# A change to a kernel

A Trainium2 kernel in Tile. Each change is traced through the code before it is run; then its result is given, and at the end why.

## The reference

~~~python
import math
import jax, jax.numpy as jnp
from jax import lax
import numpy as np
D_MODEL = 1024
BATCH = 1
SEQ = 512
DEPTH = 2
HEAD_DIM = 64
A_GROUPS = ((128, 1), (512, 4), (2048, 16))
A_HEADS_PER_GROUP = 4
A_HEADS = A_HEADS_PER_GROUP * len(A_GROUPS)
A_WIDTH = A_HEADS * HEAD_DIM
B_HEADS = D_MODEL // HEAD_DIM
B_WIDTH = B_HEADS * HEAD_DIM
N_A = DEPTH // 2
N_B = DEPTH - N_A
D_FF = 2816
CONV_W = 3
ROPE_DIM = HEAD_DIM // 4
ROPE_THETA = 500000.0
BLK = 128
EPS = 1e-6
NEG = -1e30
kernel_name = "yoco_dilated_fox_convffn_trunk"
def rms_norm(x, g):
    x32 = x.astype(jnp.float32)
    y = x32 * lax.rsqrt(jnp.mean(x32 * x32, axis=-1, keepdims=True) + EPS)
    return (y * g.astype(jnp.float32)).astype(x.dtype)
def rope_tables(T):
    pos = jnp.arange(T, dtype=jnp.float32)
    inv = ROPE_THETA ** (-jnp.arange(0, ROPE_DIM, 2, dtype=jnp.float32) / ROPE_DIM)
    ang = pos[:, None] * inv[None, :]
    return jnp.cos(ang), jnp.sin(ang)
def apply_rope(t, cos, sin):
    half = ROPE_DIM // 2
    c = cos[None, :, None, :].astype(t.dtype)
    s = sin[None, :, None, :].astype(t.dtype)
    x1 = t[..., :half]
    x2 = t[..., half:ROPE_DIM]
    return jnp.concatenate([x1 * c - x2 * s, x2 * c + x1 * s, t[..., ROPE_DIM:]], axis=-1)
def banded_attention(q, k, v, n_back):
    N, L, H, D = q.shape
    nb = L // BLK
    qb = q.reshape(N, nb, BLK, H, D)
    kb = k.reshape(N, nb, BLK, H, D)
    vb = v.reshape(N, nb, BLK, H, D)
    def with_prev(t):
        prev = jnp.pad(t[:, :-1], ((0, 0), (1, 0), (0, 0), (0, 0), (0, 0)))
        return jnp.concatenate([prev, t], axis=2)
    kc, vc = with_prev(kb), with_prev(vb)
    s = jnp.einsum('nbqhd,nbkhd->nbhqk', qb, kc).astype(jnp.float32) * (D ** -0.5)
    rel = (jnp.arange(BLK)[:, None] + BLK) - jnp.arange(2 * BLK)[None, :]
    band = (rel >= 0) & (rel <= n_back)
    has_prev = (jnp.arange(nb)[:, None, None] > 0) | (jnp.arange(2 * BLK)[None, None, :] >= BLK)
    mask = band[None] & has_prev
    s = jnp.where(mask[None, :, None], s, NEG)
    m = jnp.max(s, axis=-1, keepdims=True)
    p = jnp.exp(s - m)
    l = jnp.sum(p, axis=-1, keepdims=True)
    o = jnp.einsum('nbhqk,nbkhd->nbqhd', (p / l).astype(v.dtype), vc)
    lse = (m + jnp.log(l))[..., 0]
    return o.reshape(N, L, H, D), lse.transpose(0, 1, 3, 2).reshape(N, L, H)
def dilated_mixer(xn, w_qkv, w_o, cos, sin):
    B, T, _ = xn.shape
    qkv = xn @ w_qkv
    q, k, v = jnp.split(qkv, 3, axis=-1)
    q = apply_rope(q.reshape(B, T, A_HEADS, HEAD_DIM), cos, sin)
    k = apply_rope(k.reshape(B, T, A_HEADS, HEAD_DIM), cos, sin)
    v = v.reshape(B, T, A_HEADS, HEAD_DIM)
    G = A_HEADS_PER_GROUP
    outs, lses = [], []
    for g, (window, r) in enumerate(A_GROUPS):
        L = T // r
        Lp = -(-L // BLK) * BLK
        def gather(t):
            t = t[:, :, g * G:(g + 1) * G].reshape(B, L, r, G, HEAD_DIM)
            t = t.transpose(0, 2, 1, 3, 4).reshape(B * r, L, G, HEAD_DIM)
            return jnp.pad(t, ((0, 0), (0, Lp - L), (0, 0), (0, 0)))
        o, lse = banded_attention(gather(q), gather(k), gather(v), window // r)
        o = o[:, :L].reshape(B, r, L, G, HEAD_DIM).transpose(0, 2, 1, 3, 4).reshape(B, T, G, HEAD_DIM)
        lse = lse[:, :L].reshape(B, r, L, G).transpose(0, 2, 1, 3).reshape(B, T, G)
        outs.append(o)
        lses.append(lse)
    alpha = jax.nn.softmax(jnp.stack(lses, axis=0), axis=0)
    o = jnp.concatenate([outs[g] * alpha[g][..., None].astype(outs[g].dtype)
                         for g in range(len(A_GROUPS))], axis=2)
    return o.reshape(B, T, A_WIDTH) @ w_o
def fox_mixer(xn, w_q, w_o, k, v, c):
    B, T, _ = xn.shape
    q = (xn @ w_q).reshape(B, T, B_HEADS, HEAD_DIM)
    c_t = c.transpose(0, 2, 1)
    scale = HEAD_DIM ** -0.5
    outs = []
    for i in range(T // BLK):
        q0, q1 = i * BLK, (i + 1) * BLK
        s = jnp.einsum('bqhd,bkhd->bhqk', q[:, q0:q1], k[:, :q1]).astype(jnp.float32) * scale
        s = s + (c_t[:, :, q0:q1, None] - c_t[:, :, None, :q1])
        causal = jnp.arange(q0, q1)[:, None] >= jnp.arange(q1)[None, :]
        s = jnp.where(causal, s, NEG)
        p = jax.nn.softmax(s, axis=-1).astype(v.dtype)
        outs.append(jnp.einsum('bhqk,bkhd->bqhd', p, v[:, :q1]))
    o = jnp.concatenate(outs, axis=1)
    return o.reshape(B, T, B_WIDTH) @ w_o
def conv_ffn(xn, w_up, cw, cb, w_down):
    a = xn @ w_up
    T = a.shape[1]
    ap = jnp.pad(a, ((0, 0), (CONV_W - 1, 0), (0, 0)))
    a = sum(ap[:, j:j + T] * cw[j] for j in range(CONV_W)) + cb
    gate, val = jnp.split(a, 2, axis=-1)
    return (jax.nn.gelu(gate, approximate=True) * val) @ w_down
def setup_inputs(seed: int = 0) -> dict:
    key = jax.random.key(seed)
    ks = jax.random.split(key, 14)
    def nrm(k, shape, fan_in):
        return jax.random.normal(k, shape, jnp.float32) * fan_in ** -0.5
    return {
        "x": jax.random.normal(ks[0], (BATCH, SEQ, D_MODEL), jnp.float32),
        "norm_gains": 1.0 + 0.05 * jax.random.normal(ks[1], (DEPTH, 4, D_MODEL), jnp.float32),
        "w_qkv_a": nrm(ks[2], (N_A, D_MODEL, 3 * A_WIDTH), D_MODEL),
        "w_o_a": nrm(ks[3], (N_A, A_WIDTH, D_MODEL), A_WIDTH),
        "w_q_b": nrm(ks[4], (N_B, D_MODEL, B_WIDTH), D_MODEL),
        "w_o_b": nrm(ks[5], (N_B, B_WIDTH, D_MODEL), B_WIDTH),
        "kv_norm": 1.0 + 0.05 * jax.random.normal(ks[6], (D_MODEL,), jnp.float32),
        "w_kvf": nrm(ks[7], (D_MODEL, 2 * B_WIDTH + B_HEADS), D_MODEL),
        "b_f": 3.0 + 0.5 * jax.random.normal(ks[8], (B_HEADS,), jnp.float32),
        "w_up": nrm(ks[9], (DEPTH, D_MODEL, 2 * D_FF), D_MODEL),
        "conv_w": nrm(ks[10], (DEPTH, CONV_W, 2 * D_FF), CONV_W),
        "conv_b": 0.01 * jax.random.normal(ks[11], (DEPTH, 2 * D_FF), jnp.float32),
        "w_down": nrm(ks[12], (DEPTH, D_FF, D_MODEL), D_FF),
    }
def reference(x, norm_gains, w_qkv_a, w_o_a, w_q_b, w_o_b, kv_norm, w_kvf, b_f,
              w_up, conv_w, conv_b, w_down):
    B, T, _ = x.shape
    cos, sin = rope_tables(T)
    h = x
    k_sh = v_sh = c_sh = None
    for l in range(DEPTH):
        g = norm_gains[l]
        if l < N_A:
            mix = dilated_mixer(rms_norm(h, g[0]), w_qkv_a[l], w_o_a[l], cos, sin)
        else:
            if l == N_A:
                kvf = rms_norm(h, kv_norm) @ w_kvf
                k_sh = kvf[..., :B_WIDTH].reshape(B, T, B_HEADS, HEAD_DIM)
                v_sh = kvf[..., B_WIDTH:2 * B_WIDTH].reshape(B, T, B_HEADS, HEAD_DIM)
                log_f = jax.nn.log_sigmoid((kvf[..., 2 * B_WIDTH:] + b_f).astype(jnp.float32))
                c_sh = jnp.cumsum(log_f, axis=1)
            j = l - N_A
            mix = fox_mixer(rms_norm(h, g[0]), w_q_b[j], w_o_b[j], k_sh, v_sh, c_sh)
        h = h + rms_norm(mix, g[1])
        f = conv_ffn(rms_norm(h, g[2]), w_up[l], conv_w[l], conv_b[l], w_down[l])
        h = h + rms_norm(f, g[3])
    return h
_drawn_inputs = setup_inputs
def setup_inputs(seed=0):
    import zlib
    import numpy as np
    out = dict(_drawn_inputs(seed))
    spreads = {}
    factors = {'conv_b': 4.734}
    for name, (base, spread) in spreads.items():
        noise = np.random.default_rng([zlib.crc32(name.encode()), seed]).standard_normal(out[name].shape)
        drawn = base * np.exp(spread * noise) if base else spread * noise
        out[name] = __import__('jax').numpy.asarray(drawn.astype(out[name].dtype))
    for name, factor in factors.items():
        out[name] = (out[name] * factor).astype(out[name].dtype)
    return out
~~~

## The kernel

This version passes the check below. Parts that the changes do not touch are left out, as marked.

~~~python
from contextlib import ExitStack
import concourse.bass as bass
import concourse.tile as tile
from concourse import mybir
from concourse.masks import make_identity
from concourse._compat import with_exitstack
F32 = mybir.dt.float32
F32R = mybir.dt.float32r
BF16 = mybir.dt.bfloat16
AF = mybir.ActivationFunctionType
ALU = mybir.AluOpType
D = 1024
T = 512
NB = 4
KD = D // 128
HD = 64
DFF = 2816
NF = DFF // 128
EPS = 1e-6
# ... lines 20 to 26 stand in the diff
        self.ahead, self.ahead_dma = 4, 2
        self.raw, self.ready, self.half_done = {}, {}, []
        self.n_dma = self.n_split = self.n_get = 0
    def load(self, n):
        while self.n_dma < min(n, len(self.pieces)):
            raw = self.new_raw(self.n_dma)
            for dst, src in self.pieces[self.n_dma](raw):
                self.nc.sync.dma_start(dst, src)
            self.raw[self.n_dma] = raw
            self.n_dma += 1
    def high(self):
        if self.n_split < len(self.pieces):
            self.load(self.n_split + 1 + self.ahead_dma)
            raw, pair = self.raw.pop(self.n_split), self.new_pair()
            self.nc.scalar.copy(pair[:, 0], raw)
            self.half_done.append((raw, pair))
    def low(self):
        if self.half_done:
            raw, pair = self.half_done.pop()
            self.nc.vector.tensor_tensor(pair[:, 1], raw, pair[:, 0].bitcast(F32), ALU.subtract)
            self.ready[self.n_split] = (pair[:, 0], pair[:, 1])
            self.n_split += 1
    def take(self, k):
        self.load(self.n_split + k + self.ahead_dma)
        raws = [self.raw.pop(self.n_split + i) for i in range(k)]
        self.n_split += k
        return raws
    def high_added(self):
        self.load(self.n_split + 1 + self.ahead_dma)
        raw, pair = self.raw.pop(self.n_split), self.new_pair()
        self.nc.scalar.copy(pair[:, 0], raw)
        self.nc.scalar.activation(pair[:, 1], raw, AF.Copy, scale=-1.0)
        self.nc.gpsimd.dma_start(pair[:, 1], raw, accum_op=ALU.add)
        self.ready[self.n_split] = (pair[:, 0], pair[:, 1])
        self.n_split += 1
    def split(self, n):
        while self.n_split < min(n, len(self.pieces)):
            self.high()
            self.low()
    def get(self):
        self.n_get += 1
        self.split(self.n_get + self.ahead - 1)
        return self.ready.pop(self.n_get - 1)
@with_exitstack
def trunk_kernel(ctx, tc, x, norm_gains, w_qkv_a, w_o_a, w_q_b, w_o_b, kv_norm, w_kvf, b_f,
                 w_up, conv_w, conv_b, w_down, rope, out):
    nc = tc.nc
    act, dve, pool, pe, sp = nc.scalar, nc.vector, nc.gpsimd, nc.tensor, nc.sync
    cst = ctx.enter_context(tc.tile_pool(name="cst", bufs=1))
    p8 = ctx.enter_context(tc.tile_pool(name="p8", bufs=17))
    p4 = ctx.enter_context(tc.tile_pool(name="p4", bufs=9))
    p2 = ctx.enter_context(tc.tile_pool(name="p2", bufs=6))
    sml = ctx.enter_context(tc.tile_pool(name="sml", bufs=6))
    psp = ctx.enter_context(tc.tile_pool(name="psp", bufs=8, space=bass.MemoryType.PSUM))
    def t8(shape, dt=F32, name="t8"):
        return p8.tile(shape, dt, tag="t8", name=name)
    def t4(shape, dt=F32, name="t4"):
        return p4.tile(shape, dt, tag="t4", name=name)
    def t2(shape, dt=F32, name="t2"):
        return p2.tile(shape, dt, tag="t2", name=name)
    def bank(shape, name="bank"):
        return psp.tile(shape, F32, tag="ps", name=name)
    def small(n, name):
        return sml.tile([128, n], F32, tag=name, name=name)
    xv, outv = x[0], out[0]
    def cols(w, k0, nk, c0, nc_):
        return w[k0 * 128:(k0 + nk) * 128, c0:c0 + nc_].rearrange("(k p) c -> p k c", p=128)
    wqkv = w_qkv_a[0]
    pieces = []
    def add(f):
        pieces.append(f)
    for g in range(3):
        for s in range(4):
            def f(raw, g=g, s=s):
                v = raw.rearrange("p (k c) -> p k c", k=2)
                return [(v[:, :, 0:256], cols(wqkv, 2 * s, 2, g * 256, 256)),
                        (v[:, :, 256:512], cols(wqkv, 2 * s, 2, 768 + g * 256, 256))]
            add(f)
        if g == 0:
            for s in range(2):
                add(lambda raw, s=s: [(raw.rearrange("p (k c) -> p k c", k=4),
                                       cols(wqkv, 4 * s, 4, 1536, 256))])
    for s in range(4):
        add(lambda raw, s=s: [(raw.rearrange("p (k c) -> p k c", k=2), cols(wqkv, 2 * s, 2, 1792, 512))])
    def add_rows(w, chunks):
        for kc in chunks:
            add(lambda raw, kc=kc: [(raw, w[kc * 128:(kc + 1) * 128, :])])
    def add_cols(w, c):
        add(lambda raw, c=c: [(raw.rearrange("p (k c) -> p k c", k=8), cols(w, 0, 8, c, 128))])
    dT = [tc.dram_tile([ND, 128, 2048], F32, name=f"dT{l}") for l in range(2)]
    def add_ffn(l):
        for c in range(NF):
            add_cols(w_up[l], c * 128)
            add_cols(w_up[l], DFF + c * 128)
        for j in range(ND):
            add(lambda raw, j=j: [(raw[:, 0:512], w_down[l][j * 256:j * 256 + 128, 0:512]),
# ... lines 123 to 129 stand in the diff
        for s in range(4):
            add(lambda raw, hf=hf, s=s: [(raw.rearrange("p (k c) -> p k c", k=2),
                                          cols(w_kvf, 2 * s, 2, 1024 + hf * 512, 512))])
            if hf == 1 and s == 0:
                add_cols(w_q_b[0], 0)
        if hf == 0:
            for c in range(8):
                add_cols(w_kvf, c * 128)
    for c in range(1, 8):
        add_cols(w_q_b[0], c * 128)
    add_rows(w_o_b[0], range(8))
    add_ffn(1)
    early = []
    def new_raw(n):
        if n >= 6:
            return t4([128, 1024], name="wraw")
        if n % 2 == 0:
            early.append(t8([128, 2, 1024], name="wearly"))
        return early[-1][:, n % 2]
    W = Weights(nc, new_raw, lambda: t8([128, 2, 1024], F32R, name="w"), pieces)
    ctx.enter_context(tc.manual_schedule())
    h = cst.tile([128, NB, D], F32, name="h")
    def load_x(b):
        sp.dma_start(h[:, b, :], xv[b * 128:(b + 1) * 128, :])
    def load_gain(src, name):
        t = t4([128, D], name=name)
        sp.dma_start(t, bass.AP(tensor=src.tensor, offset=src.offset, ap=[[0, 128], [1, D]]))
        return t
    eps_t = cst.tile([128, 1], F32, name="eps_t")
    dve.memset(eps_t, EPS)
    g_row = t4([1, D], name="g_row")
    sp.dma_start(g_row, norm_gains[0:1, 0, :])
    ones = sml.tile([1, 128], F32R, tag="ones", name="ones", bufs=1)
    dve.memset(ones.bitcast(F32), 1.0)
    zero = t2([128, 512], BF16, name="zero")
    dve.memset(zero, 0.0)
    warm = bank([128, 512], name="warm")
    def warm_up(n):
        for i in range(n):
            pe.matmul(warm, zero[:, 0:128], zero, start=True, stop=True)
    load_x(0)
    W.load(2)
    load_x(1)
    W.load(3)
    load_x(2)
    W.load(4)
    rp = t4([128, 8, 32], name="rope")
    sp.dma_start(rp, rope)
    load_x(3)
    act.activation(sml.tile([128, 1], F32, tag="sd", name="warm"), eps_t, AF.Sqrt)
    ident = cst.tile([128, 128], F32, name="ident")
    make_identity(nc, ident)
    gr = t4([1, D], F32R, name="gain_h"), t4([1, D], F32R, name="gain_l")
    dve.tensor_copy(gr[0], g_row)
    dve.tensor_tensor(gr[1], g_row, gr[0].bitcast(F32), ALU.subtract)
    gain0 = [bank([128, 512], name="gain00") for _ in range(2)]
    warm_up(4)
    for part in range(2):
        for i in range(2):
            pe.matmul(gain0[i], ones, gr[part][:, i * 512:(i + 1) * 512], start=part == 0, stop=part == 1)
    warm_up(5)
    mask0 = cst.tile([128, 256], F32, name="mask0")
    mask2 = cst.tile([128, 128], F32, name="mask2")
    pool.memset(mask0, 0.0)
    pool.affine_select(mask0[:, 0:128], mask0[:, 0:128], pattern=[[1, 128]], compare_op=ALU.is_ge,
                       fill=NEG, base=0, channel_multiplier=-1)
    pool.affine_select(mask0[:, 128:256], mask0[:, 128:256], pattern=[[-1, 128]], compare_op=ALU.is_ge,
                       fill=NEG, base=0, channel_multiplier=1)
    same = cst.tile([128, 4], F32, name="same")
    dve.tensor_reduce(same, ident.rearrange("p (a c) -> p c a", c=4), axis=mybir.AxisListType.X, op=ALU.add)
    dve.tensor_scalar(same, same, -NEG, NEG, ALU.mult, ALU.add)
    dve.tensor_tensor(mask2.rearrange("p (a c) -> p a c", c=4),
                      mask0[:, 128:256].rearrange("p (a c) -> p a c", c=4),
                      same[:, None, :].to_broadcast([128, 32, 4]), ALU.add)
    def mm3(o, ah, al, bh, bl, first, last, shared=False):
        pe.matmul(o, ah, bh, start=first, stop=False, skip_group_check=shared)
        pe.matmul(o, ah, bl, start=False, stop=False, skip_group_check=shared)
# ... lines 207 to 267 left out
        for kc in range(KD):
# ... lines 269 to 271 left out
    class Proj:
# ... lines 273 to 279 left out
        def step(self, kc, b, hf, part=slice(0, 512)):
# ... lines 281 to 288 left out
        def both(self, kc, b):
            if (kc, b) not in self.done:
                self.done.add((kc, b))
                for hf in range(2):
                    self.step(kc, b, hf)
        def finish(self, bd, ahead, hook=None):
            n = self.KC - self.R
            if hook is None:
                for kc in range(self.begin, n):
                    for b in range(NB):
                        self.both(kc, b)
                    self.w[kc] = None
            else:
                self.weight(n - 1)
                for b in range(NB):
                    if b == 2:
                        hook()
                    for kc in range(n):
                        self.both(kc, b)
            for b in range(NB):
# ... lines 309 to 376 left out
    class Final:
        narrow = (NB - 1, 1)
        def __init__(self, gain_mix):
            self.mix = Mix(gain_mix)
        def out(self, b):
            self.mix.add(b, H2, lambda s: sp.dma_start(outv[b * 128:(b + 1) * 128, s], h[:, b, s]))
# ... lines 383 to 404 left out
    def load_conv(l):
        rows = t2([44, 4, 128], name="cv_rows")
        for j in range(3):
            sp.dma_start(rows[:, j, :], conv_w[l, j].rearrange("(c p) -> c p", p=128))
        sp.dma_start(rows[:, 3, :], conv_b[l].rearrange("(c p) -> c p", p=128))
# ... lines 410 to 417 left out
    def down_sums(pairs, place, queue, behind):
        live, n = [], len(pairs)
        for i in range(n + 1 + behind):
            if i < n:
                l, j = pairs[i]
                a, b = place()
                live.append((a, b))
                r = w_down[l][j * 256:j * 256 + 256, :].rearrange("(c p) d -> c p d", p=128)
                sp.dma_start(a, r[0])
                sp.dma_start(b[:, 0:512], r[1, :, 512:1024])
                sp.dma_start(b[:, 512:1024], r[1, :, 0:512])
            if 1 <= i <= n:
                a, b = live[i - 1]
                dve.tensor_tensor(a[:, 0:512], a[:, 512:1024], a[:, 0:512], ALU.subtract)
                dve.tensor_tensor(a[:, 512:1024], b[:, 0:512], a[:, 512:1024], ALU.subtract)
                dve.tensor_tensor(b[:, 0:512], b[:, 0:512], a[:, 0:512], ALU.subtract)
                dve.tensor_tensor(b[:, 512:1024], b[:, 512:1024], b[:, 0:512], ALU.subtract)
            i -= 1 + behind
            if i >= 0:
                l, j = pairs[i]
                for q, t in enumerate(live[i]):
                    queue.dma_start(dT[l][j, :, q * 1024:q * 1024 + 1024], t)
            yield
    def in_one():
        t = t8([128, 2, 1024], name="dsums")
        return t[:, 0], t[:, 1]
    def in_two():
        return [t4([128, 1024], name="dsums") for _ in range(2)]
    def ffn(l, bd, cp, nxt, ahead):
        hD = tc.dram_tile([NF, 128, T], F32, name="hD")
        hraw, hs, hc = {}, {}, {}
        def load_h(j):
            if j < NF // 2:
                hraw[j] = t4([128, 2, T], name="hraw")
                sp.dma_start(hraw[j], hD[2 * j:2 * j + 2].rearrange("c p t -> p c t"))
# ... lines 453 to 552 left out
        def pair_load(j):
            if j < ND:
                keep[j] = k = t8([128, 1536], name="dkeep")
                sp.dma_start(k[:, 0:512], hD[2 * j])
                sp.dma_start(k[:, 1024:1536], hD[2 * j + 1])
# ... lines 558 to 572 left out
        def load_t4(j):
            if j < ND:
                t4r[j] = t2([128, 512], name="dt4")
                sp.dma_start(t4r[j], dT[l][j, :, 1536:2048])
        def pair_two(j):
            r1, = W.take(1)
            load_t4(j + 1)
            k, r4 = keep.pop(j), t4r.pop(j)
            w, ac = (t8([128, 2, 1024], F32R, name="w") for _ in range(2))
            t4p = t4([128, 2, 512], F32R, name="wsum")
            act.copy(w[:, 0], r1)
            dve.tensor_tensor(k[:, s2_], k[:, a12], k[:, s2_], ALU.subtract)
            act.copy(t4p[:, 0], r4)
            act.copy(ac[:, 0, 0:768], k[:, 768:1536])
            dve.tensor_tensor(w[:, 1], r1, w[:, 0].bitcast(F32), ALU.subtract)
            dve.tensor_tensor(t4p[:, 1], r4, t4p[:, 0].bitcast(F32), ALU.subtract)
            dve.tensor_tensor(ac[:, 1, 0:768], k[:, 768:1536], ac[:, 0, 0:768].bitcast(F32), ALU.subtract)
            two[j] = ac, w, t4p
        db = {}
        def product_of(o, ac, q, w, c, bp, first):
            s = slice(q * 256 + bp * 128, q * 256 + bp * 128 + 128)
            mm3(o, ac[:, 0, s], ac[:, 1, s], w[:, 0, c], w[:, 1, c], first, False, True)
        def mul_one(j, bp):
            wa, wb, ac = one[j]
            for key, q, w, c in (((bp, 0), 0, wa, H[0]), ((bp, 1), 3, wb, H[1]),
                                 ((bp + 2, 0), 2, wb, H[0]), ((bp + 2, 1), 1, wa, H[1])):
                if j == 0:
                    db[key] = bank([128, 512], name="acc")
                product_of(db[key], ac, q, w, c, bp, j == 0)
        def combine_one(bp):
            a, b, c, d = db[bp, 0], db[bp, 1], db[bp + 2, 0], db[bp + 2, 1]
            p1, u, u3 = (t2([128, 512], name="dsum") for _ in range(3))
            act.copy(p1, a)
            dve.tensor_tensor(u, b, p1, ALU.add)
            dve.tensor_tensor(c, c, u, ALU.add)
            act.copy(u3, c)
            dve.tensor_tensor(b, d, u, ALU.add)
            dve.tensor_tensor(d, d, u3, ALU.add)
        def mul_two(j, bp):
            ac, w, t4p = two[j]
            product_of(db[bp, 0], ac, 1, w, H[0], bp, False)
            product_of(db[bp + 2, 0], ac, 2, t4p, H[0], bp, False)
            product_of(db[bp, 1], ac, 0, w, H[1], bp, False)
        def run(steps):
            for _ in steps:
                pass
        def down_pairs(po):
            n = 2 * ND
            pair_highs(3)
            for bp in range(2):
                for j in range(2):
                    mul_one(j, bp)
            for j in range(1, ND - 2):
                if j > 1:
                    mul_one(j, 0)
                    mul_one(j, 1)
                if j + 3 < ND:
                    pair_sums(j + 3)
                    pair_lows(j + 2)
                    pair_highs(j + 3)
                    if j + 3 == ND - 1:
                        load_h(ND)
                elif j + 3 == ND:
                    pair_lows(j + 2)
                if j == ND - 3:
                    W.high_added()
            W.high_added()
            prep(ND)
            load_t4(0)
            for bp in range(2):
                for j in (ND - 2, ND - 1):
                    mul_one(j, bp)
                combine_one(bp)
            one.clear()
            W.n_get += n
            pair_two(0)
            for bp in range(2):
                for kc in (n, n + 1):
                    for b in (bp, bp + 2):
# ... lines 652 to 671 stand in the diff
                    mul_two(j, bp)
                del two[j]
        def half_mm(o, w, x, s, start):
            for k in range(4):
                mm3(o, w[:, 0, k, :], w[:, 1, k, :], x[0][:, k, s], x[1][:, k, s], start and k == 0, k == 3, True)
        def up(w, o, kcs):
            wh, wl = (t.rearrange("p (k c) -> p k c", k=8) for t in w)
            for kc in kcs:
                bh, bl = xs(xT, kc, ALL)
                mm3(o, wh[:, kc, :], wl[:, kc, :], bh, bl, kc == 0, kc == KD - 1)
        base = W.n_get
        first = first_products(bd, 4)
        xT = bd.xT
        post(0, first[0:2])
        post(1, first[2:4])
        W.ahead = 1
        W.split(base + 8)
        extra = sums_in()
        begun = None
        before = None
        for c in range(2, NF):
            if c == NF - 4:
                pair_load(0)
            steps = weights(c + 2) if c + 2 < NF else iter(())
            banks = [bank([128, T], name="up") for _ in range(2)]
            if c in SEVEN:
                w = halves.pop(c)
                W.n_get += 2
                x11, x21, x22 = [(xT[0][i], xT[1][i], s) for i, s in ((0, LO), (1, LO), (1, HI))]
                o1, o2, o3, o4 = banks[0][:, LO], banks[0][:, HI], banks[1][:, LO], banks[1][:, HI]
                s1, s12, s17 = (t2([128, 256], name="csum") for _ in range(3))
                def prod(o, a, x, start=False):
                    half_mm(o, w[a], x[0:2], x[2], start)
                prod(o1, "A11", x11, True)
                prod(o2, "S2", (*XB, HI))
                prod(o3, "S3", (*XA, HI), True)
                product()
                bb = taps(*before)
                act.copy(s1, o1)
                next(steps)
                dve.tensor_tensor(s12, o2, s1, ALU.add)
                dve.tensor_tensor(s17, o3, s1, ALU.add)
                glu(before[0], bb)
                prod(o1, "A12", x21)
                prod(o2, "S1", (*XA, LO))
                prod(o3, "A22", (*XB, LO))
                next(steps)
                next(steps, None)
                dve.tensor_tensor(o4, o2, s17, ALU.add)
                begun = W.get(), bank([128, T], name="up")
                up(*begun, range(4))
                prod(o2, "S4", x22)
                next(steps, None)
                dve.tensor_tensor(o3, o3, s12, ALU.add)
                next(steps, None)
                dve.tensor_tensor(o2, o2, s1, ALU.add)
            else:
                for s in range(2):
                    if s == 0 and begun:
                        w, banks[0] = begun
                        up(*begun, range(4, KD))
                        begun = None
                    else:
                        up(W.get(), banks[s], range(KD))
                    if s == 0 and before:
                        post(*before, (lambda: pair_lows(0)) if c == NF - 1 else None)
                        if c >= NF - 2:
                            pair_highs(c - NF + 2)
                            pair_sums(c - NF + 3)
                    next(steps, None)
                    next(extra, None)
            run(steps)
            before = c, banks
            if c == NF - 3:
                pair_sums(0)
        post(*before, lambda: pair_lows(1))
# ... lines 748 to 752 left out
        po = Proj(NF, 4, get_act, 2 * ND, db)
        down_pairs(po)
        W.ahead = 4
        po.finish(nxt, ahead)
# ... lines 757 to 838 left out
    def stat_order():
        sd = tc.dram_tile([T, 8], F32, name="sd")
        sp.dma_start(sd.rearrange("(b p) c -> p b c", p=128), st0)
        sp.dma_start(st[:, 0], sd.rearrange("(l r) c -> l r c", r=4))
# ... lines 843 to 903 left out
                    kc == 0, kc == KD - 1)
            if b == 1:
                V[0] = t4([128, 4, 256], name="V0")
            if b % 2:
                act.copy(V[0][:, b - 1:b + 1, :], banks[b // 2])
                for f in between[b // 2]:
                    f()
    def later(f, *a):
        return lambda: f(*a)
    L = later
    W.ahead = 1
    ws, qk_banks = {}, {}
    def norm0(b):
        xn[b] = normed(b, rstd_h(b), gain0)
    def transpose0(b):
        transpose_in(b, xn.pop(b), xT)
    def qk0(b, *pieces):
        if b not in qk_banks:
            qk_banks[b] = bank([128, T], name="qk_ps")
        for s in pieces:
            if s not in ws:
                ws[s] = [t.rearrange("p (k c) -> p k c", k=2) for t in W.get()]
            wh, wl = ws[s]
            for k in range(2):
                kc = 2 * s + k
                ah, al = ax(0, b, kc)
                mm3(qk_banks[b], ah, al, wh[:, k, :], wl[:, k, :], kc == 0, kc == KD - 1)
    norm0(0)
    W.split(1)
    transpose0(0)
    W.split(2)
    qk0(0, 0)
    norm0(1)
    qk0(0, 1)
    W.split(3)
    transpose0(1)
    qk0(0, 2)
    norm0(2)
    qk0(1, 0)
    W.split(4)
    qk0(1, 1, 2)
    transpose0(2)
    qk0(0, 3)
    norm0(3)
    qk0(1, 3)
    qk_post(0, 0, qk_banks[0])
    qk_post(0, 1, qk_banks[1])
    reorder(0, 1)
    qk0(2, 0, 1)
    transpose0(3)
    qk0(2, 2, 3)
    W.split(5)
    qk_post(0, 2, qk_banks[2])
    qk0(3, 0, 1, 2, 3)
    W.ahead = 4
    W.split(6)
    qk_post(0, 3, qk_banks[3])
    reorder(2, 3)
    def wide_proj(g, name, post, between):
        banks = [bank([128, T], name=name) for _ in range(4)]
        for s in range(4):
            w = W.get()
            wh, wl = (t.rearrange("p (k c) -> p k c", k=2) for t in w)
            for b in range(4):
                for k in range(2):
                    kc = 2 * s + k
                    ah, al = ax(g, b, kc)
                    mm3(banks[b], ah, al, wh[:, k, :], wl[:, k, :], kc == 0, kc == KD - 1)
                if s == 3:
                    post(g, b, banks[b])
            for f in between[s]:
                f()
            next(down0, None)
    def v_post(g, b, o):
        if b == 0:
            for i in (1, 2):
                V[i] = t4([128, 4, 256], name=f"V{i}")
        act.copy(V[1][:, b, :], o[:, 0:256])
        dve.tensor_copy(V[2][:, b, :], o[:, 256:512])
    down0 = down_sums([(0, j) for j in range(ND)] + [(1, j) for j in range(3)], in_one, sp, 1)
    v_proj0([[L(qk_transpose, 0, 0), L(qk_transpose, 0, 1)],
             [L(qk_transpose, 0, 2), L(qk_transpose, 0, 3), L(scores, 0, 0), L(scores, 0, 1)]])
    wide_proj(1, "qk_ps", qk_post, [
        [L(p_transpose, 0, 0)],
        [L(scores, 0, 2), L(scores, 0, 3), L(p_transpose, 0, 1)],
        [L(p_transpose, 0, 2)],
        [stat_order, L(p_transpose, 0, 3)]])
    wide_proj(2, "qk_ps", qk_post, [
        [L(qk_transpose, 1, 0), L(qk_transpose, 1, 1)],
        [L(qk_transpose, 1, 2), L(scores, 1, 0), L(scores, 1, 1)],
        [L(qk_transpose, 1, 3), L(p_transpose, 1, 0)],
        [L(scores, 1, 2), L(scores, 1, 3), L(p_transpose, 1, 1)]])
    wide_proj(1, "v_ps", v_post, [
        [L(qk_transpose, 2, 0), L(qk_transpose, 2, 1), L(p_transpose, 1, 2)],
        [L(qk_transpose, 2, 2), L(qk_transpose, 2, 3), L(scores, 2, 0), L(scores, 2, 1), L(p_transpose, 1, 3)],
        [L(scores, 2, 2), L(scores, 2, 3), L(p_transpose, 2, 0)],
        [factors, L(p_transpose, 2, 1), L(p_transpose, 2, 2), L(p_transpose, 2, 3)]])
    for g in range(2):
        for pr in range(2):
            pv(g, pr)
    weigh(0, 0)
    weigh(0, 1)
    combine(0, 0)
    pv(2, 0)
    pv(2, 1)
    weigh(1, 0)
    combine(0, 1)
    weigh(1, 1)
    combine(1, 0)
    weigh(2, 0)
    combine(1, 1)
    weigh(2, 1)
    rows = load_conv(0)
    grow = t2([16, 128], name="g_rows")
    sp.dma_start(grow[0:8, :], kv_norm.rearrange("(k p) -> k p", p=128))
    sp.dma_start(grow[8:16, :], norm_gains[1, 0].rearrange("(k p) -> k p", p=128))
    gcol = sml.tile([128, 16], F32, tag="gcol", name="gcol", bufs=1)
    cp = []
    def late():
        combine(2, 0)
        combine(2, 1)
        cp.append(conv_columns(rows))
        pg = bank([128, 16], name="g_ps")
        pe.transpose(pg, grow, ident[:16, :16])
        dve.tensor_copy(gcol, pg)
    bd = Boundary(load_gain(norm_gains[0, 1], "gain01"), load_gain(norm_gains[0, 2], "gain02"), "xb")
    Proj(6, 4, lambda kc: (OT[kc // 2][:, 0, kc % 2, :], OT[kc // 2][:, 1, kc % 2, :])).finish(bd, 4, late)
    bd2 = SharedBoundary(load_gain(norm_gains[0, 3], "gain03"), gcol, "xk")
    ffn(0, bd, cp[0], bd2, 4)
    wf = t2([128, 8, 16], name="wf")
    sp.dma_start(wf, w_kvf[:, 2048:2064].rearrange("(k p) c -> p k c", p=128))
    wfh = sml.tile([128, 8, 16], F32R, tag="wfh", name="wfh", bufs=1)
    wfl = sml.tile([128, 8, 16], F32R, tag="wfl", name="wfl", bufs=1)
    dve.tensor_copy(wfh, wf)
    dve.tensor_tensor(wfl, wf, wfh.bitcast(F32), ALU.subtract)
    bfc = sml.tile([16, 1], F32, tag="bfc", name="bfc", bufs=1)
    sp.dma_start(bfc, b_f.rearrange("(p o) -> p o", o=1))
    kst = {}
    def halves(hh):
        own = slice(64 * hh, 64 * hh + 64)
        return own, slice(64 - 64 * hh, 128 - 64 * hh)
    def keys(c):
        o = bank([128, T], name="k_ps")
        feat_mm(W.get(), bd2.xT, o, ALL)
        if c % 2 == 0:
            kst[c // 2] = t8([128, 4, T], F32R, name=f"kst{c // 2}")
        ts = [kst[(2 * c + hh) // 4][:, (2 * c + hh) % 4, :] for hh in range(2)]
        for hh in range(2):
            own, _ = halves(hh)
            act.copy(ts[hh][own], o[own])
        for hh in range(2):
            own, other = halves(hh)
            dve.tensor_tensor(ts[hh][other], o[own], ts[hh][own].bitcast(F32), ALU.subtract)
    Vt = {}
    def values(banks, w, s, blocks):
        for b in blocks:
            for k in range(2):
                kc = 2 * s + k
                ah, al = xs(bd2.xT, kc, slice(b * 128, b * 128 + 128))
# ... lines 1063 to 1072 left out
    W.ahead = 1
    for sp_, blocks in ((0, (0, 1)), (2, (0, 1)), (0, (2,)), (2, (2,)), (0, (3,)), (2, (3,))):
# ... lines 1075 to 1077 left out
            for s in (sp_, sp_ + 1):
                values(banks, wv[s], s, (b,))
            if (sp_, b) == (2, 0):
                bd2.transpose(2)
        if (sp_, blocks) == (0, (2,)):
            bd2.transpose(3)
            W.ahead = 3
        if blocks[0] > 1:
            W.split(min(W.n_split + 1, W.n_get + W.ahead))
        if sp_ == 2 and blocks[-1] > 1:
            for bb in (blocks[0] - 2, blocks[0]):
                keep_values(0, bb, banks[bb])
    del wv
    cks = {}
    def load_ck(j):
        t = t4([128, 2, T], name="ck")
        s = cd[2 * j:2 * j + 2, :]
        sp.dma_start(t, bass.AP(tensor=s.tensor, offset=s.offset, ap=[[0, 128], [T, 2], [1, T]]))
        cks[j] = t
    qT = {}
    qps = {}
    def q_part(j, i):
        if j >= 8:
            return
        if i == 0:
            qps[j] = (bank([128, T], name="q_ps"), [t.rearrange("p (k c) -> p k c", k=8) for t in W.get()])
        o, (wh, wl) = qps[j]
        for kc in (2 * i, 2 * i + 1):
            bh, bl = xs(xTq, kc, ALL)
            mm3(o, wh[:, kc, :], wl[:, kc, :], bh, bl, kc == 0, kc == KD - 1)
    def q_high(j):
        if j >= 8:
            return
        o = qps[j][0]
        qT[j] = t = t8([128, 2, 2, T], F32R, name="qst")
        for hh in range(2):
            own, _ = halves(hh)
            act.copy(t[own, 0, hh], o[own])
    def q_low(j):
        if j >= 8:
            return
        o, t = qps.pop(j)[0], qT[j]
        for hh in range(2):
            own, other = halves(hh)
            dve.tensor_tensor(t[other, 0, hh], o[own], t[own, 0, hh].bitcast(F32), ALU.subtract)
        pool.dma_start(t[0:64, 1], t[64:128, 0])
        pool.dma_start(t[64:128, 1], t[0:64, 0])
    c8 = t2([16, T], name="c8")
    def gates():
        fo = bank([16, T], name="f_ps")
        for kc in range(KD):
            bh, bl = xs(bd2.xT, kc, ALL)
            mm3(fo, wfh[:, kc, :], wfl[:, kc, :], bh, bl, kc == 0, kc == KD - 1)
        z = t2([16, T], name="z")
        act.activation(z, fo, AF.Identity, bias=bfc)
        yield
        u = t2([16, T], name="u")
        e = t2([16, T], name="e")
        dve.tensor_scalar(u, z, -1.0, None, ALU.mult)
        dve.tensor_tensor(u, u, z, ALU.min)
        act.activation(e, u, AF.Exp)
        yield
        dve.tensor_scalar(u, e, 1.0, None, ALU.add)
        dve.scalar_tensor_tensor(e, u, -1.0, e, ALU.add, ALU.subtract)
        dve.tensor_scalar(z, z, 0.0, None, ALU.min)
        lg = t2([16, T], name="lg")
        act.activation(lg, u, AF.Ln)
        dve.reciprocal(u, u)
        yield
        dve.tensor_tensor(e, e, u, ALU.mult)
        dve.tensor_tensor(lg, lg, e, ALU.subtract)
        dve.tensor_tensor(z, z, lg, ALU.subtract)
        dve.memset(u, 1.0)
        yield
        dve.tensor_tensor_scan(c8, u, z, 0.0, ALU.mult, ALU.add)
        dve.tensor_scalar(c8, c8, 8.0, None, ALU.mult)
        yield
    cd = tc.dram_tile([16, T], F32, name="cd")
    xTq = [], []
    gate = gates()
    down1 = down_sums([(1, j) for j in range(3, ND)], in_two, pool, 0)
    for c in range(8):
        keys(c)
        for kc in range(2 * c, min(2 * c + 2, KD)):
            if kc % 4 == 0:
                for part, name in zip(xTq, ("xqh", "xql")):
                    part.append(t8([128, 4, T], F32R, name=f"{name}{kc // 4}"))
# ... lines 1165 to 1171 stand in the diff
    cqp = bank([128, 4, 16], name="cq_ps")
    for b in range(4):
        pe.transpose(cqp[:, b, :], c8[:, b * 128:(b + 1) * 128], ident[:16, :16])
    cq = sml.tile([128, 4, 16], F32, tag="cq", name="cq", bufs=1)
    dve.tensor_copy(cq, cqp)
    banks = [bank([128, 512], name="v_ps") for _ in range(4)]
    for s in range(4):
        values(banks, value_weight(), s, range(4))
        next(down1, None)
        if s == 0:
            W.ahead = 2
            q_part(0, 0)
            q_part(0, 1)
            load_ck(0)
        elif s == 1:
            q_part(0, 2)
        elif s == 2:
            q_part(0, 3)
            q_high(0)
            q_low(0)
    for b in range(4):
        keep_values(1, b, banks[b])
    prob = {}
    bia = {}
    def f_bias(j, i):
        n = (i + 1) * 128
        bias = t4([128, 2, T], name="bias")
        for hh in range(2):
            hd = 2 * j + hh
            pool.tensor_scalar(bias[:, hh, :n], cks[j][:, hh, :n], -1.0, cq[:, i, hd:hd + 1], ALU.mult, ALU.add)
        pool.affine_select(bias[:, :, n - 128:n], bias[:, :, n - 128:n], pattern=[[0, 2], [-1, 128]],
                           compare_op=ALU.is_ge, fill=NEG, base=0, channel_multiplier=1)
        bia[j, i] = bias
    def f_scores(j, i):
        n = (i + 1) * 128
        nn = max(n, 256)
        if i < 2:
            o = bank([128, 2, 256], name="s_ps")
            s = [o[:, hh] for hh in range(2)]
        else:
            s = [bank([128, T], name="s_ps") for _ in range(2)]
        for hh in range(2):
            hd = 2 * j + hh
            k = kst[hd // 4][:, hd % 4, :nn]
            for m in range(2):
                pe.matmul(s[hh][:, :nn], qT[j][:, m, hh, i * 128:(i + 1) * 128], k, start=m == 0, stop=m == 1)
        return s
    def f_exp(j, i, s):
        n = (i + 1) * 128
        bias = bia.pop((j, i))
        p = t4([128, 2, T], name="prob")
        nm, ls = small(2, "nm"), small(2, "ls")
        for hh in range(2):
            dve.tensor_tensor_reduce(p[:, hh, :n], s[hh][:, :n], bias[:, hh, :n], -0.125, BIG, ALU.add, ALU.min,
                                     nm[:, hh:hh + 1])
            act.activation(p[:, hh, :n], p[:, hh, :n], AF.Exp, bias=nm[:, hh:hh + 1], scale=-1.0,
                           accum_out=ls[:, hh:hh + 1])
        prob[j, i] = (p, ls)
    def f_norm(j, i):
        n = (i + 1) * 128
        p, ls = prob[j, i]
        rl = small(2, "rl")
        dve.reciprocal(rl, ls)
        for hh in range(2):
            dve.tensor_scalar(p[:, hh, :n], p[:, hh, :n], rl[:, hh:hh + 1], None, ALU.mult)
    pT = {}
    def f_transpose(j, i):
        p, _ = prob.pop((j, i))
        for hh in range(2):
            if i >= 2 or hh == 0:
                o = bank([128, 4, 128], name="pT_ps")
                t = t2([128, 4, 128], name="pT")
            k0 = (i + 1) * hh if i < 2 else 0
            for k in range(i + 1):
                pe.transpose(o[:, k0 + k, :], p[:, hh, k * 128:(k + 1) * 128], ident)
            if i >= 2 or hh == 1:
# ... lines 1248 to 1272 left out
    po = Proj(8, 4, lambda kc: (OTb[kc // 2][:, 0, kc % 2, :], OTb[kc // 2][:, 1, kc % 2, :]))
    wo = W.n_get + 7
    fill = [(kc, b) for b in range(2) for kc in range(4)]
    W.ahead, W.ahead_dma = 1, 1
    for i in range(3):
        q_part(1, i)
        if i == 0:
            W.split(W.n_get + 1)
    f_bias(0, 0)
    N = len(units)
    for n in range(N + 3):
# ... lines 1284 to 1304 left out
        if n >= N + 3 - len(fill):
            po.both(*fill[n - N - 3 + len(fill)])
# ... lines 1307 to 1313 left out
        if live and (i == 1 if j < 6 else (j, i) >= (6, 1) and W.n_split < wo + 4):
            W.high()
    f_out_low(7)
    W.ahead, W.ahead_dma = 4, 2
    cp = conv_columns(load_conv(1))
    bd = Boundary(load_gain(norm_gains[1, 1], "gain11"), load_gain(norm_gains[1, 2], "gain12"), "xc")
    po.finish(bd, 4)
    ffn(1, bd, cp, Final(load_gain(norm_gains[1, 3], "gain13")), 0)
_INS = ["x", "norm_gains", "w_qkv_a", "w_o_a", "w_q_b", "w_o_b", "kv_norm", "w_kvf", "b_f",
        "w_up", "conv_w", "conv_b", "w_down"]
# ... lines 1324 to 1352 left out
~~~

## The check

Each version is built for the chip and then run in the instruction-level simulator with its race detector on. The run must end, and the outputs must be finite and agree with the reference within bounds. A version can fail by a data race, a semaphore race, a deadlock, NaN or inf, wrong values, a read of memory that it has not written, or a refusal by the build. The simulator fills memory that was never written with NaN and refuses most reads of bytes that still belong to an earlier tile. Tile gives a tile its slot at its first write; tiles of one tag take their slots in the order in which the code first writes them, while other ready work may be reordered; a deadlock over slots is found when the kernel is built.

## Change 1, to the kernel above

~~~diff
--- before.py
+++ after.py
@@ -20,7 +20,7 @@
 NEG = -1e30
 BIG = 3.0e38
 SEVEN = range(6, 19, 2)
-ND = 7
+ND = 8
 class Weights:
     def __init__(self, nc, new_raw, new_pair, pieces):
         self.nc, self.new_raw, self.new_pair, self.pieces = nc, new_raw, new_pair, pieces
@@ -123,7 +123,7 @@
                                   (raw[:, 512:1024], dT[l][j, :, 0:512])])
             add(lambda raw, j=j: [(raw, dT[l][j, :, 512:1536])])
         plain = [*range(2 * ND, NF)]
-        add_rows(w_down[l], [*plain[:2], 1, 3, *plain[2:4], *range(5, 2 * ND, 2), *plain[4:]])
+        add_rows(w_down[l], [*plain[:2], *range(1, 2 * ND, 2), *plain[2:]])
     add_rows(w_o_a[0], range(6))
     add_ffn(0)
     for hf in range(2):
@@ -652,20 +652,10 @@
                         po.both(kc, b)
             pair_two(1)
             for j in range(ND):
-                if j == 2:
-                    W.n_get += 2
-                    pair_two(j + 1)
-                    for kc in (n + 2, n + 3):
-                        for b in range(NB):
-                            po.both(kc, b)
-                if j == 1:
-                    W.split(W.n_split + 1)
-                    W.split(W.n_split + 1)
-                    pair_two(2)
-                if 2 <= j < ND - 2:
+                if j < ND - 2:
                     pair_two(j + 2)
                 if j == ND - 1:
-                    W.n_get += ND - 2
+                    W.n_get += ND
                 if j >= ND - 2:
                     W.split(W.n_split + 2)
                 for bp in range(2):
@@ -1165,7 +1155,7 @@
             bd2.second(xTq, kc)
         if 1 <= c <= 5:
             next(gate)
-        if c in (0, 1):
+        if c in (0, 1, 2):
             next(down1)
         if c == 6:
             sp.dma_start(cd, c8)
~~~

### Trace

1. Hunks in order.
   - `ND` goes from 7 to 8. It sizes `dT`, the `add_ffn` pieces, both `down_sums` lists, `keep`, `one`, `two`, and `Proj(NF, 4, get_act, 2 * ND, db)`.
   - `add_rows` gets a new order for the `w_down` rows.
   - The `down_pairs` tail loses the branches for `j == 1` and `j == 2`, runs `pair_two(j + 2)` from j=0, and uses `W.n_get += ND`. It touches tags t8, t4, t2 and the eight `db` banks.
   - `next(down1)` now also runs at c=2. It touches t4 tiles, the Pool DMA queue and `dT[1]`.

2. Piece order. After the 16 paired pieces, `plain` is 16..21, so the rows are 16,17, then 1,3,5,7,9,11,13,15, then 18..21. That is 14 rows.
   - Consumption starts with two `W.high_added()` calls, rows 16 and 17.
   - `pair_two(0)` takes 1 and `pair_two(1)` takes 3. The loop takes 5 at j=0, 9 at j=2 and 15 at j=5.
   - `W.split(W.n_split + 2)` at j=6 and j=7 splits 18,19 and 20,21.
   Every piece meets its consumer.

3. Does `n_get` still name the right keys in `ready`? With B the index of the first paired piece, `W.n_get += n` gives B+16. `po.both` on 16 and 17 pops B+16 and B+17, exactly where the `high_added` calls stored them, leaving B+18. Eight takes occupy B+18..B+25, and `W.n_get += ND` at j=7 gives B+26, the key of row 18. The four remaining gets end at B+30, which is 16+14. The keys close.

4. Are chunks 16..21 each multiplied once? `finish` runs `range(self.begin, n)` with n = 22-4 = 18. If `begin` is the passed `2 * ND`, that covers 16 and 17, and `done` suppresses the repeats. The last four are 18..21. The removed branch multiplied n+2 and n+3, which were 16 and 17 at ND=7. At ND=8 those would be 18 and 19, left to the last four, so its removal fits. The body of `Proj` is partly left out.

5. First phase of `down_pairs`: `range(1, ND - 2)` is 1..5. `pair_sums(j + 3)` covers 4..7, `pair_lows` covers 3..7 with its last call at j=5, and `load_h(8)` comes at j=4. `mul_one` covers 2..5 in the loop, with 0,1 before and 6,7 after. All eight pairs are reached.

6. Slots of t8, 17 in all. One more `keep` tile may live until `pair_two`. With eight `keep`, six tiles for `one[6]` and `one[7]`, two `high_added` pairs and possibly one for `prep`, the count is 17, which fits. The allocations in `pair_highs`, `pair_sums` and `prep` are left out, so this total is only indicative. In the second phase three generations of `two` are live (0,1,2 at j=0). The former j=2 trip also had 2,3,4 live, each with one t4 `wsum`. `mul_two(0)` needs only earlier writes, so no cycle appears in the printed lines.

7. PSUM: `db` has keys (0..3, 0..1), eight banks as before. The accumulating products keep `j == 0` as their first. Removing the plain products inside the loop changes no start flag.

8. `down1` has pairs (1,3)..(1,7), so n=5, `behind` 0 and 6 iterations. Calls: c=0,1,2 and then four `next(down1, None)`, seven in all. Iteration 5 runs at s=2 and stores (1,7), the same place as the last store before. `in_two` takes two t4 tiles at c=2. Iteration 2 stores (1,4) there, while (1,5) waits through the remaining keys, as one pair did before. The generator completes.

9. `down0` was not edited, but its list is `[(0, j) for j in range(ND)] + [(1, j) for j in range(3)]`, now 8+3 = 11 pairs with `behind` 1. The loop is `range(n + 1 + behind)`: 13 iterations, formerly 12. Who drives it? The printed calls are the `next(down0, None)` at the end of each s trip in `wide_proj`. `wide_proj` is called three times after `down0` is created (QK of group 1, QK of group 2, V), giving 3*4 = 12 calls. At ND=7 this matches exactly.

10. By hand at ND=8.
    - Call 1 is i=0: load of (0,0).
    - Call 3 is i=2: load (0,2), subtract (0,1), store (0,0).
    - Call 11 is i=10: load of the last pair (1,2), subtract (1,1), store (1,0).
    - Call 12 is i=11: subtract (1,2), then `i -= 1 + behind` gives 9, the store of (1,1).
    - Iteration i=12 would give index 10 and `queue.dma_start(dT[l][j, ...], t)` for (1,2). No printed call reaches it.

11. Could another generator write `dT[1][2]`? `down1` starts at j=3, so no. Could an unseen line advance `down0`? The head of `v_proj0` and several helpers are left out. The printed tail of `v_proj0` runs `for f in between[b // 2]: f()` with no `next(down0, None)` after it, unlike `wide_proj`. An unseen call would rescue the store, but no printed line shows one.

12. Is the missing region read? `add_ffn(1)` creates for j=2 the piece `dT[l][j, :, 0:512]` and the piece `dT[l][j, :, 512:1536]`, and `load_t4` reads `dT[l][j, :, 1536:2048]`. `ffn(1, ...)` loads all three. Nothing printed has written those 128 x 2048 floats. They would feed the split weights, then `mul_one(2, ...)` and `mul_two(2, ...)`, and so the output. Layer 0 is complete, since (0,7) has index 7 and is stored at i=9.

13. Weighing. Piece order, `n_get`, banks and `down1` close. The t8 count is tight but shows no cycle. The first fault met is the final `down0` iteration, which the printed calls never run: layer 1 reads the sums of pair 2 from DRAM that was never written. This holds on every schedule, because the store is never emitted. The forecast is a read of unwritten memory, with the doubt resting on the omitted helpers.

Verdict before the run: it reads memory that it has not written, or goes out of bounds (chance of passing: 36 in 100).

### Result

The version produced NaN or inf.

~~~text
NonfiniteError: dT1_76 has 65536 nan elements, 100%
~~~

## Trying a fix

Steps 9 to 12 of the trace found this fault. The 65536 elements of `dT1_76` are 128 x 512, the size of the piece `dT[l][j, :, 0:512]`, for l=1 and by those steps j=2. This repair supplies a thirteenth advance of `down0`; one after the last `wide_proj` only emits the missing store.

~~~diff
--- before.py
+++ after.py
@@ -989,4 +989,5 @@
         [L(scores, 2, 2), L(scores, 2, 3), L(p_transpose, 2, 0)],
         [factors, L(p_transpose, 2, 1), L(p_transpose, 2, 2), L(p_transpose, 2, 3)]])
+    next(down0, None)
     for g in range(2):
         for pr in range(2):
~~~

Thirteen advances match the thirteen iterations for 11 pairs. The last advance takes no tile and only stores (1, 2), whose subtractions stand in the twelfth. Its t8 tile lives slightly longer, with no t8 allocation between, so a slot cycle is unlikely. The failed run got through the build and as far as a layer 1 read. What remains is a value error in the eighth pair that the NaN hid, or the error bound. Chance of passing: 87 in 100.

The patched version passed the check.

The run confirms that the thirteenth advance of `down0` removes the NaN and that the rest of change 1 agrees with the reference within bounds; the patched version was not run on a chip. The patch cures the fault by emitting the missing store and gives up no part of the change. A thirteenth advance is not the only possible repair: starting `down1` at pair (1,2) is another place to mend, since its seven calls exceed its six iterations by one.

## Why change 1 failed

The rule that decides the case: a generator advanced by hand does only the iterations that its calls of `next` reach, and `down_sums` stores a pair `1 + behind` iterations after its load. The rule comes from the code's own call count; that the unwritten memory reads as NaN comes from the check's description. Before the change 7+3 = 10 pairs needed 12 iterations, which matched the 12 printed calls. By the code a chip would be harmed too: no instruction writes these sums, so layer 1 would multiply stale DRAM contents (not run).

The trace in hindsight. The forecast was right. Steps 9 and 10 decided it, and both hold; step 12 followed the missing block to its readers. Step 11 rested on the left-out head of `v_proj0`; the failing result settles that no hidden call rescues the store. Step 6 was an estimate over left-out allocations and step 4 leaned on the partly printed `Proj`. The patched version keeps `ND = 8` and the new tail, and its pass settles the doubts about slots and chunk coverage for the check.

To carry over. When a constant lengthens the work list of a generator that is advanced by hand, count the iterations it needs, trailing store stages included, against every `next` call, also for generators the diff does not edit. A `next(gen, None)` hides surplus calls, and nothing reports a generator left unfinished.
